# A change to a kernel

A Trainium2 kernel in Tile. Each change is traced through the code before it is run; then its result is given, and at the end why.

## The inputs

From the reference program:

~~~python
D_MODEL = 1024
BATCH = 1
SEQ = 128
DEPTH = 2
DEC_BATCH = 1
DEC_SEQ = 512
PAST_LEN = 256
GRID_W = 64
HEAD_DIM = 64
MIX_WIDTH = D_MODEL
DIFF_WIDTH = MIX_WIDTH // 2
GQA_WIDTH = MIX_WIDTH - DIFF_WIDTH
DIFF_HEADS = DIFF_WIDTH // (2 * HEAD_DIM)
GQA_Q_HEADS = GQA_WIDTH // HEAD_DIM
GQA_KV_HEADS = 2
GQA_REP = GQA_Q_HEADS // GQA_KV_HEADS
DIFF_QK_COLS = 2 * DIFF_HEADS * HEAD_DIM
DIFF_V_COLS = DIFF_HEADS * 2 * HEAD_DIM
GQA_Q_COLS = GQA_Q_HEADS * HEAD_DIM
GQA_KV_COLS = GQA_KV_HEADS * HEAD_DIM
IN_COLS = 2 * DIFF_QK_COLS + DIFF_V_COLS + GQA_Q_COLS + 2 * GQA_KV_COLS
IN_SPLITS = (DIFF_QK_COLS,
             2 * DIFF_QK_COLS,
             2 * DIFF_QK_COLS + DIFF_V_COLS,
             2 * DIFF_QK_COLS + DIFF_V_COLS + GQA_Q_COLS,
             2 * DIFF_QK_COLS + DIFF_V_COLS + GQA_Q_COLS + GQA_KV_COLS)
FFN_HIDDEN = ((8 * D_MODEL + 3 * 256 - 1) // (3 * 256)) * 256
Q_BLOCK = 128
ROPE_THETA = 10000.0
EPS = 1e-6
~~~

The reference program's inputs, by name, type and shape:

~~~text
x_prompt: float32 [1, 128, 1024]
x_sample: float32 [1, 512, 1024]
cache_diff_k: float32 [1, 2, 256, 4, 2, 64]
cache_diff_v: float32 [1, 2, 256, 4, 128]
cache_gqa_k: float32 [1, 2, 256, 2, 64]
cache_gqa_v: float32 [1, 2, 256, 2, 64]
c: float32 [1, 1024]
c_ctx: float32 [1024]
w_mod: float32 [2, 1024, 6144]
b_mod: float32 [2, 6144]
norm_attn: float32 [2, 1024]
w_in: float32 [2, 1024, 2304]
q_norm_a: float32 [2, 64]
k_norm_a: float32 [2, 64]
lambda_q1: float32 [2, 64]
lambda_k1: float32 [2, 64]
lambda_q2: float32 [2, 64]
lambda_k2: float32 [2, 64]
subln: float32 [2, 128]
q_norm_b: float32 [2, 64]
k_norm_b: float32 [2, 64]
w_out: float32 [2, 1024, 1024]
norm_ffn: float32 [2, 1024]
w_gate_up: float32 [2, 1024, 5632]
w_down: float32 [2, 2816, 1024]
~~~

## The kernel

This version passes the check below. Parts that the changes do not touch are left out, as marked.

~~~python
import math
import numpy as np
import concourse.bacc as bacc
import concourse.bass as bass
import concourse.tile as tile
from concourse import mybir
from concourse.bass_utils import run_bass_kernel_spmd
from concourse.masks import make_identity
F32 = mybir.dt.float32
F32R = mybir.dt.float32r
I32 = mybir.dt.int32
AF = mybir.ActivationFunctionType
ALU = mybir.AluOpType
AX = mybir.AxisListType
PSUM = bass.MemoryType.PSUM
P = 128
D = 1024
KC = D // P
DEPTH = 2
SEQ = 128
DEC = 512
NT = SEQ + DEC
NTILE = NT // P
PAST = 256
HID = 2816
# ... lines 26 to 28 left out
HALF = NT // 2
NKEY = DEC + SEQ + PAST
CTX0 = DEC
OLD0 = DEC + SEQ
PARTS = (8, 8, 6)
class Net:
    def __init__(self, nc, tc, ins, outs, pools):
        self.nc, self.tc, self.ins, self.outs = nc, tc, ins, outs
        self.sb, self.ps = pools
    def t(self, shape, tag, dt=F32, bufs=1):
        return self.sb.tile(shape, dt, tag=tag, name=tag, bufs=bufs)
    def S(self):
        return self.ps.tile([P, 1024], F32, tag="S", name="S", bufs=3)
    def mm(self):
        return self.ps.tile([P, 512], F32, tag="mm", name="mm", bufs=2)
    def acc2(self):
        s = self.S()
        return s, s[:, 0:HALF], s[:, 512:512 + HALF]
    def split(self, hi, lo, src, bias=None):
        nc = self.nc
        if bias is None:
            nc.scalar.activation(hi, src, AF.Copy)
            nc.vector.tensor_tensor(lo, src, hi.bitcast(F32), ALU.subtract)
        else:
            nc.scalar.activation(hi, src, AF.Identity, bias=bias)
            nc.vector.scalar_tensor_tensor(lo, src, bias, hi.bitcast(F32), ALU.add, ALU.subtract)
    def rsqrt(self, out, src, scale, n):
# ... lines 56 to 59 left out
        v.tensor_scalar(a, src, scale, EPS, ALU.mult, ALU.add)
        v.tensor_scalar(b.bitcast(I32), a.bitcast(I32), 1, None, ALU.logical_shift_right)
        v.tensor_scalar(c.bitcast(I32), b.bitcast(I32), -1, 0x5F3759DF, ALU.mult, ALU.add)
        for i in range(3):
            v.scalar_tensor_tensor(b, c, -0.5, a, ALU.mult, ALU.mult)
            v.tensor_tensor(b, b, c, ALU.mult)
            v.scalar_tensor_tensor(out if i == 2 else c, b, 1.5, c, ALU.add, ALU.mult)
    def setup(self):
        nc, ins = self.nc, self.ins
        self.ident = self.t([P, P], "ident")
        make_identity(nc, self.ident)
# ... lines 71 to 74 left out
        for l in range(DEPTH):
            r = self.t([P, P], "rows", bufs=2)
            nc.vector.memset(r, 0.0)
            nc.sync.dma_start(r[0:48], ins["b_mod"][l].rearrange("(r c) -> r c", c=P))
            nc.sync.dma_start(r[48:56], ins["norm_attn"][l].rearrange("(r c) -> r c", c=P))
            nc.sync.dma_start(r[56:64], ins["norm_ffn"][l].rearrange("(r c) -> r c", c=P))
            nc.sync.dma_start(r[64:65], ins["subln"][l:l + 1])
            if l == 0:
                nc.sync.dma_start(r[72:80], ins["c"].rearrange("o (r c) -> (o r) c", c=P))
                nc.sync.dma_start(r[80:88], ins["c_ctx"].rearrange("(r c) -> r c", c=P))
            self.rows.append(r)
        self.vec, self.modT = [], []
        for l in range(DEPTH):
            pt = self.mm()
            nc.tensor.transpose(pt[:, 0:P], self.rows[l], self.ident)
            v = self.t([P, 96], "vec", bufs=2)
            nc.vector.tensor_copy(v, pt[:, 0:96])
            self.vec.append(v)
            self.modT.append(self.t([P, 48, 2], "modT", bufs=2))
# ... lines 94 to 97 left out
    def setup_layers(self):
        nc, ins = self.nc, self.ins
        nc.sync.dma_start(self.rope, ins["rope"].rearrange("(t p) d -> p t d", p=P))
        self.gain, self.nlam = [], []
        for l in range(DEPTH):
            g = self.t([P, 4, HD], "gain", bufs=2)
            for i, n in enumerate(("q_norm_a", "k_norm_a", "q_norm_b", "k_norm_b")):
                nc.sync.dma_start(g[:, i], ins[n][l].partition_broadcast(P))
            lv = self.t([P, 4, HD], "P", bufs=3)
            for i, n in enumerate(("lambda_q1", "lambda_q2", "lambda_k1", "lambda_k2")):
                nc.sync.dma_start(lv[:, i], ins[n][l].partition_broadcast(P))
            for i in (0, 2):
                nc.vector.tensor_scalar(g[:, i], g[:, i], HD ** -0.5, None, ALU.mult)
            self.gain.append(g)
            s = self.t([P, 2], "lams", bufs=1)
            nc.vector.tensor_tensor(lv[:, 0:2], lv[:, 0:2], lv[:, 2:4], ALU.mult)
            nc.vector.tensor_reduce(s, lv[:, 0:2], AX.X, ALU.add)
            nc.scalar.activation(s, s, AF.Exp)
            lam = self.t([P, 1], "lam", bufs=2)
            init = 0.8 - 0.6 * math.exp(-0.3 * l)
            nc.vector.scalar_tensor_tensor(lam, s[:, 0:1], init, s[:, 1:2], ALU.add, ALU.subtract)
            self.nlam.append(lam)
            nc.vector.tensor_scalar(self.vec[l][:, 64:65], self.vec[l][:, 64:65], 1.0 - init, None, ALU.mult)
    def load_x(self):
        nc, ins = self.nc, self.ins
        self.xT = [self.t([P, NT], f"x{k}") for k in range(KC)]
        halves = {}
        for h in range(2):
            for t in range(NTILE):
                xt = self.t([P, 512], f"k{h * NTILE + t}")
                src = ins["x_prompt"][0] if t == 0 else ins["x_sample"][0, (t - 1) * P:t * P]
                nc.sync.dma_start(xt, src[:, h * 512:(h + 1) * 512])
                halves[h, t] = xt
        self.stat_begin()
        for k in range(KC):
            ps = self.S()
            for t in range(NTILE):
                nc.tensor.transpose(ps[:, t * P:(t + 1) * P], halves[k // 4, t][:, (k % 4) * P:(k % 4 + 1) * P],
# ... lines 136 to 160 stand in the diff
        m = self.t([P, 512], "P", bufs=3)
        nc.vector.tensor_copy(m, acc)
        pt = self.mm()
        for i in range(4):
            nc.tensor.transpose(pt[:, i * P:(i + 1) * P], m[:, i * P:(i + 1) * P], self.ident)
        for c in range(2):
            src = pt.rearrange("p (i j c) -> p j i c", i=4, j=4)[:, :, :, c]
            dst = self.modT[l][:, 16 * g:16 * g + 16, c].rearrange("p (j i) -> p j i", i=4)
            bias = self.vec[l][:, 16 * g:16 * g + 16].rearrange("p (j i) -> p j i", i=4)
            nc.vector.tensor_tensor(dst, src, bias, ALU.add)
        yield
    def m(self, l, which, k, c):
        return self.modT[l][:, which * KC + k, c:c + 1]
    def stat_begin(self):
        self.ssq = self.t([P, NT], "PT", bufs=2)
    def stat_add(self, k):
# ... lines 177 to 179 left out
        else:
            sq = self.t([P, NT], "P", bufs=3)
            nc.scalar.activation(sq, self.xT[k], AF.Square)
            nc.vector.tensor_tensor(self.ssq, self.ssq, sq, ALU.add)
    def scale_vec(self, l, which):
        nc = self.nc
        a = self.t([P, KC, 2], "A", bufs=2)
        off = 48 if which == 0 else 56
        mo = 8 if which == 0 else 32
        for c in range(2):
            nc.vector.scalar_tensor_tensor(a[:, :, c], self.modT[l][:, mo:mo + KC, c], 1.0,
                                           self.vec[l][:, off:off + KC], ALU.add, ALU.mult)
        return a
    def norm(self, l, which):
        nc = self.nc
        a = self.scale_vec(l, which)
        sh = 0 if which == 0 else 3
        st = self.mm()
        for t in range(NTILE):
            nc.tensor.matmul(st[:, t:t + 1], lhsT=self.ssq[:, t * P:(t + 1) * P], rhs=self.ones, start=True, stop=True)
        r = self.t([P, NTILE], "rstd", bufs=2)
        self.rsqrt(r, st[:, 0:NTILE], 1.0 / D, NTILE)
        rb = self.S()
        for t in range(NTILE):
            nc.tensor.matmul(rb[:, t * P:(t + 1) * P], lhsT=r[:, t:t + 1].broadcast_to([P, P]), rhs=self.ident,
                             start=True, stop=True)
        hi = [self.t([P, NT], f"hi{k}", F32R) for k in range(KC)]
        lo = [self.t([P, NT], f"lo{k}", F32R) for k in range(KC)]
        segs = ((0, P, 1), (P, HALF, 0), (HALF, NT, 0))
        for s, e, c in segs:
            for k in range(KC):
                tmp = self.t([P, NT], "Q", bufs=6)[:, 0:e - s]
                nc.vector.scalar_tensor_tensor(tmp, self.xT[k][:, s:e], a[:, k, c:c + 1], rb[:, s:e],
                                               ALU.mult, ALU.mult)
                self.split(hi[k][:, s:e], lo[k][:, s:e], tmp, bias=self.m(l, sh, k, c))
        return hi, lo
    def wstream(self):
        ins = self.ins
        specs = []
        def rows(w):
            return lambda c0, n: lambda raw: [(raw[:, :, 0:n], w[:, c0:c0 + n].rearrange("(k p) c -> p k c", p=P))]
        for l in range(DEPTH):
            w = ins["w_in"][l]
            for b in self.blocks:
                c0 = b[1]
                key = ("in", l, c0)
                if b[0] == "qb":
                    r0 = b[2]
                    def load(raw, w=w, r0=r0):
                        out = []
                        for r in range(2):
                            for g in range(2):
                                c = 1536 + g * 256 + (r0 + r) * HD
                                out.append((raw[:, :, (2 * r + g) * HD:(2 * r + g + 1) * HD],
                                            w[:, c:c + HD].rearrange("(k p) c -> p k c", p=P)))
                        return out
                else:
                    load = rows(w)(c0, 256)
                for i in range(2):
                    specs.append((key, KC, load, (slice(4 * i, 4 * i + 4), slice(0, 256)), [4, 256]))
            w = ins["w_out"][l]
            for c0 in range(0, D, 256):
                def load(raw, w=w, c0=c0):
                    out = [(raw[:, 0:4, :], w[0:512, c0:c0 + 256].rearrange("(k p) c -> p k c", p=P))]
                    for g in range(2):
                        out.append((raw[g * 64:(g + 1) * 64, 4:8, :],
                                    w[512 + g * 256:512 + (g + 1) * 256, c0:c0 + 256].rearrange("(r p) c -> p r c", p=HD)))
                    return out
                for i in range(2):
                    specs.append((("out", l, c0), KC, load, (slice(0, KC), slice(i * P, (i + 1) * P)), [KC, P]))
            j0 = 0
            for n in PARTS:
                w = ins["w_gate_up"][l]
                for j in range(j0, j0 + n, 2):
                    for i in range(2):
                        for u in range(2):
                            c0 = u * HID + j * P
                            specs.append((("gu", l, c0), KC, rows(w)(c0, 256),
                                          (slice(0, KC), slice(i * P, (i + 1) * P)), [KC, P]))
                w = ins["w_down"][l][j0 * P:(j0 + n) * P]
                for c0 in range(0, D, 256):
                    for i in range(2):
                        specs.append((("dn", l, j0, c0), n, rows(w)(c0, 256),
                                      (slice(0, n), slice(i * P, (i + 1) * P)), [n, P]))
# ... lines 264 to 266 left out
    def w_load(self, upto):
        while self.loaded < min(upto, len(self.specs)):
            key, n, load, sl, shape = self.specs[self.loaded]
            if key not in self.raws:
                raw = self.t([P, 2048], "raw", bufs=2)
                v = raw.rearrange("p (k c) -> p k c", c=256)[:, 0:n]
                for dst, src in load(v):
                    self.nc.sync.dma_start(dst, src)
                self.raws[key] = v
            self.loaded += 1
    def w_prep(self, upto):
        upto = min(upto, len(self.specs))
        while self.prepped < upto:
            i = self.prepped
            self.w_load(i + 1)
            key, n, load, sl, shape = self.specs[i]
            src = self.raws[key][:, sl[0], sl[1]]
            hi = self.t([P, 1024], "whi", F32R, bufs=4).rearrange("p (k c) -> p k c", c=shape[1])[:, 0:shape[0]]
            lo = self.t([P, 1024], "wlo", F32R, bufs=4).rearrange("p (k c) -> p k c", c=shape[1])[:, 0:shape[0]]
            self.split(hi, lo, src)
            self.wt[i] = (hi, lo)
            self.prepped += 1
    def w_next(self, ahead=2):
        i = self.pos
        self.w_prep(i + 1 + ahead)
        self.pos += 1
        return self.wt.pop(i)
    def prod(self, out, pairs):
        n = len(pairs)
        for i, ((lh, ll), (rh, rl)) in enumerate(pairs):
            self.nc.tensor.matmul(out, lhsT=lh, rhs=rh, start=(i == 0), stop=False)
            self.nc.tensor.matmul(out, lhsT=lh, rhs=rl, start=False, stop=False)
# ... lines 299 to 316 stand in the diff
        w = [self.w_next(0 if final else 2), self.w_next(0 if final else 2)]
        dst = []
        if kind in ("qa", "qb"):
            pr0 = arg if kind == "qa" else arg + 4
            dst = [self.t([P, NTILE, P], f"q{pr0 + i}") for i in range(2)]
            self.q.update({pr0 + i: dst[i] for i in range(2)})
        elif kind == "ka":
            dst = [self.t([P, NTILE, P], "Q", bufs=6) for i in range(2)]
        elif kind == "kv":
            dst = [self.t([P, NTILE, P], "Q", bufs=6)]
        nh = 2 * len(dst)
        ss = self.t([P, NTILE * 4], "ss", bufs=2)[:, 0:NTILE * nh] if nh else None
        for t0, nt in ((0, 2), (2, 2), (4, 1)):
            ps = self.S() if nt == 2 else self.mm()
            for i in range(nt):
                tt = (t0 + i) * P
# ... lines 333 to 338 stand in the diff
                continue
            for i, d in enumerate(dst):
                nc.scalar.activation(d[:, t0:t0 + nt, :], pv[:, :, i * P:(i + 1) * P], AF.Copy)
            if kind == "kv":
                nc.scalar.activation(self.V[:, t0:t0 + nt, 512:640], pv[:, :, P:2 * P], AF.Copy)
            sq = self.t([P, 2, 256], "P", bufs=3)[:, 0:nt, 0:nh * HD]
            nc.scalar.activation(sq, pv[:, :, 0:nh * HD], AF.Square)
# ... lines 346 to 356 stand in the diff
                                                      self.V[:, 0, 0:512]))
            return
        nh = 2 * len(dst)
        r = self.t([P, NTILE * 4], "rq", bufs=2)[:, 0:NTILE * nh]
        self.rsqrt(r, ss, 1.0 / HD, NTILE * nh)
        r = r.rearrange("p (t h) -> p t h", t=NTILE)
        gi = {"qa": 0, "ka": 1, "qb": 2, "kv": 3}[kind]
        for i, d in enumerate(dst):
            self.finish_heads(l, d, r[:, :, 2 * i:2 * i + 2], gi)
            pr = arg + i
            if kind == "ka":
                late.append(lambda d=d, pr=pr: nc.sync.dma_start(
                    outs["dk"][0, l, :, pr].rearrange("s c d -> s (c d)"), d[:, 0]))
            elif kind == "kv":
                late.append(lambda d=d: nc.sync.dma_start(outs["gk"][0, l].rearrange("s h d -> s (h d)"), d[:, 0]))
                late.append(lambda: nc.sync.dma_start(outs["gv"][0, l].rearrange("s h d -> s (h d)"),
                                                      self.V[:, 0, 512:640]))
            if kind in ("ka", "kv"):
                self.stack_keys(l, pr, d)
    def finish_heads(self, l, d, r, gi):
        nc = self.nc
        v = d.rearrange("p t (h e) -> p t h e", e=HD)
        nc.vector.tensor_tensor(v, v, r.unsqueeze(3).broadcast_to([P, NTILE, 2, HD]), ALU.mult)
        f = d.rearrange("p t (h e) -> p (t h) e", e=HD)
        nc.gpsimd.tensor_tensor(f, f, self.gain[l][:, gi:gi + 1].broadcast_to([P, 2 * NTILE, HD]), ALU.mult)
        lat = v[:, 1:NTILE]
# ... lines 383 to 385 left out
        for a in range(2):
            s = sin[:, :, a * hh:(a + 1) * hh].unsqueeze(2).broadcast_to([P, 4, 2, hh])
            nc.gpsimd.tensor_tensor(tmp[:, :, :, a * hh:(a + 1) * hh], lat[:, :, :, (1 - a) * hh:(2 - a) * hh], s,
                                    ALU.mult)
        nc.vector.tensor_tensor(lat, lat, cos.unsqueeze(2).broadcast_to([P, 4, 2, HD]), ALU.mult)
        nc.vector.tensor_tensor(lat, lat, tmp, ALU.add)
    def load_cache(self, l):
        nc, ins = self.nc, self.ins
        self.q = {}
        self.V = self.t([P, NTILE + 2, 640], "V")
        self.ks, self.ck = {}, {}
        for pr in range(5):
            ck = self.t([P, 2, P], f"q{pr + 3}")
            old = ins["cache_diff_k"][0, l, :, pr] if pr < 4 else ins["cache_gqa_k"][0, l]
            nc.sync.dma_start(ck, old.rearrange("(t p) a d -> p t (a d)", p=P))
            self.ck[pr] = ck
        nc.sync.dma_start(self.V[:, NTILE:, 0:512], ins["cache_diff_v"][0, l].rearrange("(t p) h d -> p t (h d)", p=P))
        nc.sync.dma_start(self.V[:, NTILE:, 512:640], ins["cache_gqa_v"][0, l].rearrange("(t p) h d -> p t (h d)", p=P))
    def stack_keys(self, l, pr, d):
        nc = self.nc
        ka = self.t([P, NKEY], f"k{2 * pr}", F32R)
        kb = self.t([P, NKEY], f"k{2 * pr + 1}", F32R)
        self.ks[pr] = (ka, kb)
        ck = self.ck[pr]
        ps = self.S()
        tiles = [d[:, t] for t in range(1, NTILE)] + [d[:, 0]] + [ck[:, t] for t in range(2)]
        for i, src in enumerate(tiles):
            nc.tensor.transpose(ps[:, i * P:(i + 1) * P], src, self.ident)
        src = ps[:, 0:NKEY]
        nc.scalar.activation(ka[0:64], src[0:64], AF.Copy)
# ... lines 416 to 530 stand in the diff
        hi, lo = mix
        st = self.S()
        for h in range(4):
            o = self.q[h].rearrange("p t c -> p (t c)")
            sq = self.t([P, NT], "P", bufs=3)
            nc.scalar.activation(sq, o, AF.Square)
            for t in range(NTILE):
                c = h * NTILE + t
                nc.tensor.matmul(st[:, c:c + 1], lhsT=sq[:, t * P:(t + 1) * P], rhs=self.ones, start=True, stop=True)
        r = self.t([P, 4 * NTILE], "rsub", bufs=1)
        self.rsqrt(r, st[:, 0:4 * NTILE], 1.0 / P, 4 * NTILE)
        for h in range(4):
            yield
            o = self.q[h].rearrange("p t c -> p (t c)")
            rb = self.S()
            for t in range(NTILE):
                c = h * NTILE + t
                nc.tensor.matmul(rb[:, t * P:(t + 1) * P], lhsT=r[:, c:c + 1].broadcast_to([P, P]), rhs=self.ident,
# ... lines 549 to 555 stand in the diff
            self.stat_begin()
        for mb in range(KC):
            w = self.w_next()
            s, a0, a1 = self.acc2()
            for out, c in ((a0, 0), (a1, HALF)):
                self.prod(out, [((w[0][:, k], w[1][:, k]), (hi[k][:, c:c + HALF], lo[k][:, c:c + HALF]))
                                for k in range(n)])
            x = self.xT[mb]
            for b, e, c, src in ((0, P, 1, a0[:, 0:P]), (P, HALF, 0, a0[:, P:HALF]), (HALF, NT, 0, a1)):
# ... lines 565 to 571 stand in the diff
            ahi = [None] * n
            alo = [None] * n
            for j in range(n):
                wg = self.w_next()
                g, g0, g1 = self.acc2()
                for out, c in ((g0, 0), (g1, HALF)):
                    self.prod(out, [((wg[0][:, k], wg[1][:, k]), (hi[k][:, c:c + HALF], lo[k][:, c:c + HALF]))
                                    for k in range(KC)])
                sg = self.t([P, 2, HALF], "P", bufs=3)
                nc.scalar.activation(sg, g.rearrange("p (t c) -> p t c", c=512)[:, :, 0:HALF], AF.Silu)
                wu = self.w_next()
                u, u0, u1 = self.acc2()
                for out, c in ((u0, 0), (u1, HALF)):
                    self.prod(out, [((wu[0][:, k], wu[1][:, k]), (hi[k][:, c:c + HALF], lo[k][:, c:c + HALF]))
                                    for k in range(KC)])
                nc.vector.tensor_tensor(sg, u.rearrange("p (t c) -> p t c", c=512)[:, :, 0:HALF], sg, ALU.mult)
# ... lines 588 to 594 stand in the diff
            ps = self.S()
            for t in range(NTILE):
                nc.tensor.transpose(ps[:, t * P:(t + 1) * P], self.xT[k][:, t * P:(t + 1) * P], self.ident)
            o = self.t([P, NTILE, P], "Q", bufs=6)
            src = ps[:, 0:NT].rearrange("p (t c) -> p t c", c=P)
            if k % 2:
                nc.vector.tensor_copy(o, src)
            else:
                nc.scalar.copy(o, src)
            nc.sync.dma_start(self.outs["yp"][0][:, k * P:(k + 1) * P], o[:, 0])
            nc.sync.dma_start(self.outs["ys"][0][:, k * P:(k + 1) * P].rearrange("(t p) c -> p t c", p=P), o[:, 1:])
    def run(self):
# ... lines 607 to 621 stand in the diff
        "subln", "q_norm_b", "k_norm_b", "w_out", "norm_ffn", "w_gate_up", "w_down")
_OUTS = (("yp", (1, SEQ, D)), ("ys", (1, DEC, D)), ("dk", (1, DEPTH, SEQ, 4, 2, HD)), ("dv", (1, DEPTH, SEQ, 4, 2 * HD)),
         ("gk", (1, DEPTH, SEQ, 2, HD)), ("gv", (1, DEPTH, SEQ, 2, HD)))
def rope_table():
    t = np.arange(DEC)
    freqs = np.float32(10000.0) ** (-np.arange(0, HD // 2, 2, dtype=np.float32) / np.float32(HD // 2))
    row = (t // GRID_W).astype(np.float32)[:, None] * freqs
    col = (t % GRID_W).astype(np.float32)[:, None] * freqs
    ang = np.concatenate([row, col], axis=-1).astype(np.float32)
    c, s = np.cos(ang), np.sin(ang)
    return np.ascontiguousarray(np.concatenate([c, c, -s, s], axis=-1).astype(np.float32))
def kernel(**inputs):
    nc = bacc.Bacc("TRN2", target_bir_lowering=False, num_devices=1, dynamic_dma_scratch_size=1024)
    arrays, ins, outs = {}, {}, {}
    for name in _INS + ("rope",):
        a = rope_table() if name == "rope" else np.ascontiguousarray(inputs[name])
        arrays["in_" + name] = a
        ins[name] = nc.dram_tensor("in_" + name, a.shape, mybir.dt.from_np(a.dtype), kind="ExternalInput").ap()
    for name, shape in _OUTS:
        outs[name] = nc.dram_tensor("out_" + name, shape, F32, kind="ExternalOutput").ap()
    with tile.TileContext(nc, schedule_with_timeline_sim=True) as tc:
        with tc.tile_pool(name="sb", bufs=1) as sb, tc.tile_pool(name="ps", bufs=1, space=PSUM) as ps:
            Net(nc, tc, ins, outs, (sb, ps)).run()
    r = run_bass_kernel_spmd(nc, [arrays], core_ids=[0])
    got = r.results[0]
    return tuple(got["out_" + name] for name, _ in _OUTS)
~~~

## The check

Each version is built for the chip and then run in the instruction-level simulator with its race detector on. The run must end, and the outputs must be finite and agree with the reference within bounds. A version can fail by a data race, a semaphore race, a deadlock, NaN or inf, wrong values, a read of memory that it has not written, or a refusal by the build. The simulator fills memory that was never written with NaN and refuses most reads of bytes that still belong to an earlier tile. Tile gives a tile its slot at its first write; tiles of one tag take their slots in the order in which the code first writes them, while other ready work may be reordered; a deadlock over slots is found when the kernel is built. The race detector takes semaphore waits and drains, with what follows from them, as order. Queue order serves between TensorE's matmuls and transposes, except in the row-tile case below; on another engine it does not order a compute instruction's write after an earlier compute instruction's read, whatever the distance. It also counts as data races, when nothing orders them, two engines on one PSUM bank and 32-partition quadrant, reads included; two matmuls from different row tiles of one tiling mode into one bank and quadrant; and two Pool instructions in which different Q7 cores both read or both write the same 16 partitions, the cores being counted from each operand's start partition. A wait on an engine's compute instruction covers its earlier compute instructions. Most reads of SBUF or PSUM bytes last written under another tensor's name are refused, padding included.

## Change 1, to the kernel above

~~~diff
--- before.py
+++ after.py
@@ -136,25 +136,28 @@
                                     self.ident)
             nc.vector.tensor_copy(self.xT[k], ps[:, 0:NT])
             self.stat_add(k)
-    def mod(self, l, g, wide):
-        nc = self.nc
-        w = self.ins["w_mod"]
+    def mod(self, l, g, place):
+        nc = self.nc
         acc = self.mm()
         for k in range(KC):
-            src = w[l, k * P:(k + 1) * P, g * 2048:(g + 1) * 2048]
-            if wide and k % 2:
-                parts = [self.t([P, 1024], tag, bufs=4) for tag in ("whi", "wlo")]
-            else:
-                raw = self.t([P, 2048], "raw", bufs=2)
-                parts = [raw[:, 0:1024], raw[:, 1024:2048]]
-            if wide and k % 2:
-                for i in range(2):
-                    nc.sync.dma_start(parts[i], src[:, i * 1024:(i + 1) * 1024])
-            else:
-                nc.sync.dma_start(raw, src)
+            src = self.ins["w_mod"][l, k * P:(k + 1) * P, g * 2048:(g + 1) * 2048]
+            if place == "Q":
+                dst = [self.t([P, 512], "Q", bufs=6) for _ in range(4)]
+            elif place == "V":
+                if k == g == 0:
+                    self.ring = self.t([P, 2, 2048], "V")
+                dst = [self.ring[:, k % 2]]
+            elif k % 2:
+                dst = [self.t([P, 1024], tag, bufs=4) for tag in ("whi", "wlo")]
+            else:
+                dst = [self.t([P, 2048], "raw", bufs=2)]
+            n = 2048 // len(dst)
+            for i, d in enumerate(dst):
+                nc.sync.dma_start(d, src[:, i * n:(i + 1) * n])
             for j in range(4):
+                c = j * 512
                 nc.tensor.matmul(acc[32 * j:32 * j + 32, :], lhsT=self.cT[:, k, :],
-                                 rhs=parts[j // 2][:, (j % 2) * 512:(j % 2 + 1) * 512],
+                                 rhs=dst[c // n][:, c % n:c % n + 512],
                                  start=(k == 0), stop=(k == KC - 1), tile_position=(0, 32 * j))
             if k < KC - 1:
                 yield
@@ -299,18 +302,19 @@
             self.nc.tensor.matmul(out, lhsT=ll, rhs=rh, start=False, stop=(i == n - 1))
     blocks = (("ka", 512, 0), ("ka", 768, 2), ("kv", 2048, 4), ("va", 1024, 0), ("va", 1280, 256),
               ("qa", 0, 0), ("qa", 256, 2), ("qb", 1536, 0), ("qb", 1792, 2))
-    def project(self, l, h):
+    def project(self, l, h, side):
         self.load_cache(l)
-        post, late = None, []
+        left, self.late = [], []
+        n = len(self.blocks)
         for i, block in enumerate(self.blocks):
-            done = self.project_block(l, h, block, i == len(self.blocks) - 1)
-            if post:
-                self.project_post(l, late, *post)
-            post = done
-        self.project_post(l, late, *post)
-        for f in late:
-            f()
-    def project_block(self, l, h, block, final):
+            if i == n - 1:
+                self.Q = {0: self.stack([self.q[0][:, t] for t in range(1, NTILE)])}
+            done = self.project_block(l, h, block, i == n - 1, side if i > 2 else [])
+            left.append(done)
+            if i and i < n - 1:
+                self.project_post(l, *left.pop(0))
+        return left
+    def project_block(self, l, h, block, final, side):
         nc = self.nc
         hi, lo = h
         kind, c0, arg = block
@@ -333,6 +337,7 @@
                 self.prod(ps[:, i * 512:i * 512 + 256],
                           [((hi[k][:, tt:tt + P], lo[k][:, tt:tt + P]),
                             (w[k // 4][0][:, k % 4], w[k // 4][1][:, k % 4])) for k in range(KC)])
+            self.step(side)
             pv = ps.rearrange("p (t c) -> p t c", c=512)[:, 0:nt]
             if kind == "va":
                 nc.scalar.activation(self.V[:, t0:t0 + nt, arg:arg + 256], pv[:, :, 0:256], AF.Copy)
@@ -346,11 +351,22 @@
             nc.vector.tensor_reduce(ss.rearrange("p (t h) -> p t h", t=NTILE)[:, t0:t0 + nt],
                                     sq.rearrange("p t (h d) -> p t h d", d=HD), AX.X, ALU.add)
         return kind, arg, dst, ss
-    def project_post(self, l, late, kind, arg, dst, ss):
+    def flush(self):
+        for f in self.late:
+            f()
+        self.late.clear()
+    @staticmethod
+    def step(side):
+        while side:
+            try:
+                next(side[0])
+                return
+            except StopIteration:
+                side.pop(0)
+    def project_post(self, l, kind, arg, dst, ss):
         nc, outs = self.nc, self.outs
-        for f in late:
-            f()
-        late.clear()
+        self.flush()
+        late = self.late
         if kind == "va":
             if arg:
                 late.append(lambda: nc.sync.dma_start(outs["dv"][0, l].rearrange("s h d -> s (h d)"),
@@ -416,115 +432,175 @@
         nc.scalar.activation(kb[64:128], src[64:128], AF.Copy)
         nc.vector.tensor_tensor(ka[64:128], src[0:64], ka[0:64].bitcast(F32), ALU.subtract)
         nc.vector.tensor_tensor(kb[0:64], src[64:128], kb[64:128].bitcast(F32), ALU.subtract)
-    def scores(self, Q, j, ks, t):
-        nc = self.nc
-        Qd, Ql = Q[j], Q[2]
+    def stack(self, tiles):
+        nc = self.nc
+        ps = self.mm()
+        for i, src in enumerate(tiles):
+            nc.tensor.transpose(ps[:, i * P:(i + 1) * P], src, self.ident)
+        Q = [self.t([P, 512], "Q", F32R, bufs=6) for _ in range(3)]
+        for j in range(2):
+            own, other = slice(64 * j, 64 * j + 64), slice(64 - 64 * j, 128 - 64 * j)
+            nc.scalar.activation(Q[j][own], ps[own], AF.Copy)
+            nc.vector.tensor_tensor(Q[2][own], ps[own], Q[j][own].bitcast(F32), ALU.subtract)
+            nc.sync.dma_start(Q[j][other].bitcast(F32), Q[j][own].bitcast(F32))
+        return Q
+    def dots(self, out, Q, j, cols, keys, k0):
+        nc = self.nc
+        n = out.shape[1]
+        own = slice(64 * j, 64 * j + 64)
+        nc.tensor.matmul(out, lhsT=Q[j][:, cols], rhs=keys[:, k0:k0 + n], start=True, stop=False)
+        nc.tensor.matmul(out, lhsT=Q[2][own, cols], rhs=keys[own, k0:k0 + n], start=False, stop=True)
+    def scores(self, pr, t):
+        nc = self.nc
+        n = DEC + PAST
+        out = []
+        for j in range(2):
+            s = self.S()
+            keys = self.ks[min(pr, 4)][j]
+            cols = slice((t - 1) * P, t * P)
+            self.dots(s[:, 0:DEC], self.Q[pr], j, cols, keys, 0)
+            self.dots(s[:, DEC:n], self.Q[pr], j, cols, keys, OLD0)
+            mx = self.t([P, 1], "mx", bufs=8)
+            nc.vector.tensor_reduce(mx, s[:, 0:n], AX.X, ALU.max, negate=True)
+            p = (self.t([P, 1024], "whi", bufs=4) if j == 0 else self.t([P, n], "P", bufs=3))[:, 0:n]
+            den = self.t([P, 1], "den", bufs=8)
+            nc.scalar.activation(p, s[:, 0:n], AF.Exp, bias=mx, accum_out=den)
+            r = self.t([P, 1], "rden", bufs=8)
+            nc.vector.reciprocal(r, den)
+            out.append((p, r))
+        return out
+    def scores_ctx(self, Q, pairs):
+        nc = self.nc
         s = self.S()
-        n = P if t == 0 else DEC + PAST
-        cols = slice(t * P, (t + 1) * P)
-        regs = ((0, P, CTX0),) if t == 0 else ((0, DEC, 0), (DEC, DEC + PAST, OLD0))
-        kk = ks[j]
-        for a, b, k0 in regs:
-            nc.tensor.matmul(s[:, a:b], lhsT=Qd[:, cols], rhs=kk[:, k0:k0 + b - a], start=True, stop=False)
-            nc.tensor.matmul(s[:, a:b], lhsT=Ql[64 * j:64 * j + 64, cols], rhs=kk[64 * j:64 * j + 64, k0:k0 + b - a],
-                             start=False, stop=True)
-        mx = self.t([P, 1], "mx", bufs=8)
-        nc.vector.tensor_reduce(mx, s[:, 0:n], AX.X, ALU.max, negate=True)
-        p = self.t([P, 1024], "whi", bufs=4)[:, 0:n] if j == 0 else self.t([P, 768], "P", bufs=3)[:, 0:n]
-        den = self.t([P, 1], "den", bufs=8)
-        nc.scalar.activation(p, s[:, 0:n], AF.Exp, bias=mx, accum_out=den)
-        r = self.t([P, 1], "rden", bufs=8)
+        sv = s.rearrange("p (h c) -> p h c", c=P)
+        for i, pr in enumerate(pairs):
+            for j in range(2):
+                self.dots(sv[:, 2 * i + j], Q, j, slice(i * P, (i + 1) * P), self.ks[min(pr, 4)][j], CTX0)
+        mx = self.t([P, 8], "mxc", bufs=1)
+        nc.vector.tensor_reduce(mx, sv, AX.X, ALU.max, negate=True)
+        p = self.t([P, 8, P], "whi", bufs=4)
+        den = self.t([P, 8], "denc", bufs=1)
+        for i in range(8):
+            nc.scalar.activation(p[:, i], sv[:, i], AF.Exp, bias=mx[:, i:i + 1], accum_out=den[:, i:i + 1])
+        r = self.t([P, 8], "rdenc", bufs=1)
         nc.vector.reciprocal(r, den)
         return p, r
-    def stack_queries(self, pr):
-        nc = self.nc
-        ps = self.S()
-        for t in range(NTILE):
-            nc.tensor.transpose(ps[:, t * P:(t + 1) * P], self.q[pr][:, t], self.ident)
-        Q = [self.t([P, NT], "Q", F32R, bufs=6) for _ in range(3)]
-        src = ps[:, 0:NT]
-        for j in range(2):
-            half = src[64 * j:64 * j + 64]
-            nc.scalar.activation(Q[j][64 * j:64 * j + 64], half, AF.Copy)
-            nc.sync.dma_start(Q[j][64 - 64 * j:128 - 64 * j].bitcast(F32), Q[j][64 * j:64 * j + 64].bitcast(F32))
-            nc.vector.tensor_tensor(Q[2][64 * j:64 * j + 64], half, Q[j][64 * j:64 * j + 64].bitcast(F32), ALU.subtract)
-        return Q
-    def weights(self, l, isA, num):
+    def combine(self, l, p0, r0, p1, r1):
+        self.nc.gpsimd.tensor_scalar(p1, p1, r1, self.nlam[l], ALU.mult, ALU.mult)
+        self.nc.vector.scalar_tensor_tensor(p0, p0, r0, p1, ALU.mult, ALU.subtract)
+    def mix_values(self, l, pr, t, num, mix):
         nc = self.nc
         (p0, r0), (p1, r1) = num
+        isA = pr < 4
         if isA:
-            nc.gpsimd.tensor_scalar(p1, p1, r1, self.nlam[l], ALU.mult, ALU.mult)
-            nc.vector.scalar_tensor_tensor(p0, p0, r0, p1, ALU.mult, ALU.subtract)
-            return [p0]
-        nc.gpsimd.tensor_scalar(p0, p0, r0, 1.0, ALU.mult, ALU.mult)
-        nc.gpsimd.tensor_scalar(p1, p1, r1, 1.0, ALU.mult, ALU.mult)
-        return [p0, p1]
-    def mix_values(self, l, pr, t, num, mix):
-        nc = self.nc
-        isA = pr < 4
-        vi = [0] if t == 0 else list(range(1, NTILE + 2))
-        n = len(vi) * P
+            self.combine(l, p0, r0, p1, r1)
+            ws = [p0]
+        else:
+            nc.gpsimd.tensor_scalar(p0, p0, r0, 1.0, ALU.mult, ALU.mult)
+            nc.gpsimd.tensor_scalar(p1, p1, r1, 1.0, ALU.mult, ALU.mult)
+            ws = [p0, p1]
         pts = []
-        for j, p in enumerate(self.weights(l, isA, num)):
-            if t or not j:
-                ps = self.S()
-            c0 = 0 if t else j * P
-            for i in range(len(vi)):
-                nc.tensor.transpose(ps[:, c0 + i * P:c0 + (i + 1) * P], p[:, i * P:(i + 1) * P], self.ident)
-            pt = self.t([P, 1024], "wlo", bufs=4)[:, 0:n]
+        nk = NTILE + 1
+        for j, p in enumerate(ws):
+            ps = self.S()
+            for i in range(nk):
+                nc.tensor.transpose(ps[:, i * P:(i + 1) * P], p[:, i * P:(i + 1) * P], self.ident)
+            pt = self.t([P, 1024], "wlo", bufs=4)[:, 0:nk * P]
             if j:
-                nc.vector.tensor_copy(pt, ps[:, c0:c0 + n])
-            else:
-                nc.scalar.activation(pt, ps[:, c0:c0 + n], AF.Copy)
+                nc.vector.tensor_copy(pt, ps[:, 0:nk * P])
+            else:
+                nc.scalar.activation(pt, ps[:, 0:nk * P], AF.Copy)
             pts.append(pt)
         if t == 1:
             self.o = self.mm()
-        o = self.o[:, (t - 1) * P:t * P] if t else ps[:, 512:512 + P]
-        for i, v in enumerate(vi):
-            first, last = i == 0, i == len(vi) - 1
+        o = self.o[:, (t - 1) * P:t * P]
+        for i in range(nk):
+            first, last = i == 0, i == nk - 1
             if isA:
-                nc.tensor.matmul(o, lhsT=self.V[:, v, pr * P:(pr + 1) * P], rhs=pts[0][:, i * P:(i + 1) * P],
+                nc.tensor.matmul(o, lhsT=self.V[:, i + 1, pr * P:(pr + 1) * P], rhs=pts[0][:, i * P:(i + 1) * P],
                                  start=first, stop=last)
             else:
                 for j in range(2):
-                    nc.tensor.matmul(o[64 * j:64 * j + 64], lhsT=self.V[:, v, 512 + 64 * j:576 + 64 * j],
+                    nc.tensor.matmul(o[64 * j:64 * j + 64], lhsT=self.V[:, i + 1, 512 + 64 * j:576 + 64 * j],
                                      rhs=pts[j][:, i * P:(i + 1) * P], start=first, stop=last,
                                      tile_position=(0, 64 * j))
-        if t in (0, 4):
-            cols = slice(P, NT) if t else slice(0, P)
-            src = self.o if t else o
+        if t == 4:
             if isA:
-                nc.vector.tensor_copy(self.q[pr].rearrange("p t c -> p (t c)")[:, cols], src)
-            else:
-                self.split(mix[0][pr][:, cols], mix[1][pr][:, cols], src)
-    def attention(self, l):
+                nc.vector.tensor_copy(self.q[pr].rearrange("p t c -> p (t c)")[:, P:NT], self.o)
+            else:
+                self.split(mix[0][pr][:, P:NT], mix[1][pr][:, P:NT], self.o)
+    def mix_ctx(self, l, pairs, num, mix):
+        nc = self.nc
+        p, r = num
+        isA = pairs[0] < 4
+        if isA:
+            for i in range(4):
+                a, b = 2 * i, 2 * i + 1
+                self.combine(l, p[:, a], r[:, a:a + 1], p[:, b], r[:, b:b + 1])
+            ws = [p[:, 2 * i] for i in range(4)]
+        else:
+            nc.gpsimd.tensor_tensor(p, p, r.unsqueeze(2).broadcast_to([P, 8, P]), ALU.mult)
+            ws = [p[:, i] for i in range(8)]
+        ps = self.S()
+        for i, w in enumerate(ws):
+            nc.tensor.transpose(ps[:, i * P:(i + 1) * P], w, self.ident)
+        pt = self.t([P, 8, P], "wlo", bufs=4)
+        n = len(ws)
+        nc.scalar.activation(pt[:, 0:n], ps[:, 0:n * P].rearrange("p (h c) -> p h c", c=P), AF.Copy)
+        o = self.S()
+        for i, pr in enumerate(pairs):
+            oc = o[:, i * P:(i + 1) * P]
+            if isA:
+                nc.tensor.matmul(oc, lhsT=self.V[:, 0, pr * P:(pr + 1) * P], rhs=pt[:, i], start=True, stop=True)
+            else:
+                for j in range(2):
+                    nc.tensor.matmul(oc[64 * j:64 * j + 64], lhsT=self.V[:, 0, 512 + 64 * j:576 + 64 * j],
+                                     rhs=pt[:, 2 * i + j], start=True, stop=True, tile_position=(0, 64 * j))
+        for i, pr in enumerate(pairs):
+            oc = o[:, i * P:(i + 1) * P]
+            if isA:
+                nc.vector.tensor_copy(self.q[pr][:, 0], oc)
+            else:
+                self.split(mix[0][pr][:, 0:P], mix[1][pr][:, 0:P], oc)
+    def attention(self, l, left):
         mix = ([self.t([P, NT], f"hi{k}", F32R) for k in range(KC)],
                [self.t([P, NT], f"lo{k}", F32R) for k in range(KC)])
-        units = [(pr, t) for pr in range(8) for t in (1, 2, 3, 4, 0)]
-        side = [self.mod(l, 1, False), self.mod(l, 2, False)]
-        if l + 1 < DEPTH:
-            side.append(self.mod(l + 1, 0, False))
+        groups = [0, "A", 1, 2, 3, 4, "B", 5, 6, 7]
+        members = {"A": (0, 1, 2, 3), "B": (4, 5, 6, 7)}
+        units = []
+        for g in groups:
+            units += [(g, 0)] if g in members else [(g, t) for t in (1, 2, 3, 4)]
         norm = self.subln(l, mix)
-        Q = {0: self.stack_queries(0)}
         queue = []
-        for u, (pr, t) in enumerate(units):
-            ks = self.ks[pr if pr < 4 else 4]
-            queue.append((pr, t, [self.scores(Q[pr], j, ks, t) for j in range(2)]))
-            if t == 2 and pr < 7:
-                Q[pr + 1] = self.stack_queries(pr + 1)
+        def finish():
+            g, t, num = queue.pop(0)
+            if g in members:
+                self.mix_ctx(l, members[g], num, mix)
+            else:
+                self.mix_values(l, g, t, num, mix)
+        for u, (g, t) in enumerate(units):
+            if g in members:
+                queue.append((g, t, self.scores_ctx(self.Q.pop(g), members[g])))
+            else:
+                queue.append((g, t, self.scores(g, t)))
+            if t in (0, 2):
+                i = groups.index(g) + 1
+                if i < len(groups):
+                    n = groups[i]
+                    self.Q[n] = self.stack([self.q[pr][:, 0] for pr in members[n]] if n in members else
+                                           [self.q[n][:, t] for t in range(1, NTILE)])
+            if left and u % 2:
+                self.project_post(l, *left.pop(0))
             if len(queue) > 2:
-                a, b, num = queue.pop(0)
-                self.mix_values(l, a, b, num, mix)
-            if u >= 22:
+                finish()
+            if u == 5:
+                self.flush()
+            if u >= 20:
                 next(norm, None)
-            while side:
-                if next(side[0], self) is not self:
-                    break
-                side.pop(0)
-            if not side and u > 32:
+            if u > 28:
                 self.w_load(self.pos + 4)
-        for a, b, num in queue:
-            self.mix_values(l, a, b, num, mix)
+        while queue:
+            finish()
         return mix
     def subln(self, l, mix):
         nc = self.nc
@@ -549,7 +625,7 @@
                                  start=True, stop=True)
             nc.vector.scalar_tensor_tensor(o, o, self.vec[l][:, 64:65], rb[:, 0:NT], ALU.mult, ALU.mult)
             self.split(hi[h], lo[h], o)
-    def residual(self, l, act, which, n, last):
+    def residual(self, l, act, which, n, last, side=()):
         nc = self.nc
         hi, lo = act
         if last:
@@ -565,7 +641,8 @@
                 nc.vector.scalar_tensor_tensor(x[:, b:e], src, self.m(l, which, mb, c), x[:, b:e], ALU.mult, ALU.add)
             if last:
                 self.stat_add(mb)
-    def ffn(self, l, h):
+            self.step(side)
+    def ffn(self, l, h, side):
         nc = self.nc
         hi, lo = h
         for pi, n in enumerate(PARTS):
@@ -588,7 +665,8 @@
                 ahi[j] = self.t([P, NT], f"k{j}", F32R)
                 alo[j] = self.t([P, NT], f"q{j}", F32R)
                 self.split(ahi[j], alo[j], sg.rearrange("p t c -> p (t c)"))
-            self.residual(l, (ahi, alo), 5, n, pi == len(PARTS) - 1 and l < DEPTH - 1)
+                self.step(side)
+            self.residual(l, (ahi, alo), 5, n, pi == len(PARTS) - 1 and l < DEPTH - 1, side)
     def store(self):
         nc = self.nc
         for k in range(KC):
@@ -607,15 +685,19 @@
         self.wstream()
         self.setup()
         self.load_x()
-        for _ in self.mod(0, 0, True):
+        for _ in self.mod(0, 0, "start"):
             pass
         self.setup_layers()
         for l in range(DEPTH):
             self.w_prep(self.pos + 2)
-            self.project(l, self.norm(l, 0))
-            mix = self.attention(l)
+            side = [] if l else [self.mod(l, 1, "Q"), self.mod(l, 2, "Q")]
+            left = self.project(l, self.norm(l, 0), side)
+            mix = self.attention(l, left)
             self.residual(l, mix, 2, KC, True)
-            self.ffn(l, self.norm(l, 1))
+            side = [self.mod(l + 1, g, "V") for g in range(3)] if l + 1 < DEPTH else []
+            self.ffn(l, self.norm(l, 1), side)
+            while side:
+                self.step(side)
         self.store()
 _INS = ("x_prompt", "x_sample", "cache_diff_k", "cache_diff_v", "cache_gqa_k", "cache_gqa_v", "c", "c_ctx", "w_mod",
         "b_mod", "norm_attn", "w_in", "q_norm_a", "k_norm_a", "lambda_q1", "lambda_k1", "lambda_q2", "lambda_k2",
~~~

### Trace

1. Hunks in order.
- `mod`: weight staging chosen by `place`: tag "Q" (4×[P,512], bufs=6), a ring under tag "V" ([P,2,2048]), or whi/wlo/raw. `acc` stays on "mm" (bufs=2).
- `project`: pair 0 is stacked before the last block; blocks 7 and 8 are post-processed later (`left`); `side` is stepped from block 3.
- `project_block`: `self.step(side)` after each token group's `prod`.
- `flush`, `step`, `project_post`: `late` becomes `self.late`.
- `stack` (mm tile, three "Q" F32R tiles, SBUF DMA with `.bitcast(F32)`), `dots`, `scores`, `scores_ctx`, `mix_ctx`: the context tile is batched in groups A and B; new tags mxc, denc, rdenc.
- `attention`: 34 units; norm from u=20; `w_load` from u=29.
- `residual`, `ffn`: step `side`.
- `run`: layer 0 mods 1 and 2 go into projection, layer 1 mods into the FFN.

2. Mod indexing. "Q": n=512, `dst[j][:, 0:512]`. "V": n=2048, `dst[0][:, c:c+512]`. whi/wlo: n=1024, index c//1024. All match `src`. The four column tiles of `acc` are separate quadrants, each with its own `start` at k=0.

3. Steps in projection, layer 0. Blocks 3 to 8 give 18 steps. Each generator yields 7 times plus once after the tail, 8 in all: mod 1 takes steps 1-8 (tail at block 5, step 2), mod 2 steps 9-16 (tail at block 8, step 1).

4. "mm" slots in projection. Do `acc` and the (4,1) group deadlock?
- Block 3: acc1 takes slot A, ps(4,1) slot B, released by the V copy.
- Block 4: ps in B again.
- Block 5: step 2 copies acc1 to `m`, pt takes B; ps(4,1) takes either; step 3 writes acc2 at k=0, with acc1 already released.
- Blocks 6 and 7: acc2 plus one ps.
- Before block 8: `stack` needs one slot beside acc2 and releases it after its activations and subtracts. Step 1 copies acc2 before pt is written.
At most two tiles are live at once, and every release comes earlier in program order.

5. "Q" slots (6). ka blocks hold 2 each, with posts lagging one block; kv holds 1. At block 3 the kv `d` is live until post(2) and its late `gk` DMA, flushed in post(3) after block 4. During blocks 3-4: d (1) plus 4 mod tiles, each freed by its own matmul, gives 5; the next k rolls through freed slots. The tag of `tmp` in `finish_heads` is left out. At block 8, `stack` holds 3 long-lived tiles, and mod 2 has k=7 left (steps 9-15 cover k=0..6). It needs 4 tiles with 3 free: the fourth DMA waits for matmul j=0, which needs only `dst[0]`. That matmul precedes on PE, so the count resolves without a cycle.

6. "Q" in attention. u=0: Q0; u=1 stacks QA (6 live). u=4 (A, t=0) stacks Q1 after Q0's last scores at u=3. u=6 stacks Q2 after QA's read at u=4. Pattern holds to u=27 (stack 7). If `tmp` sits on "Q", posts at u=1 and u=3 would meet six live tiles; those lines are left out.

7. Readiness of q. Pairs 0-1 are posted after block 6 and pairs 2-3 after block 7, so stack(0) and stack(A) read finished tiles. Block 7 (q4,q5) is posted at u=1, block 8 (q6,q7) at u=3; first read of q4 is at u=14, of group B at u=18. "ss" bufs=2: blocks 7 and 8 are both live; block 6's was released at its post. q3..q7 replace `ck`, read by `stack_keys` earlier.

8. Overwrites of q. Group A's finish (u=6) writes `q[pr][:,0]`, read by stack(A) at u=1. Pair g's finish writes columns P:NT after its stack. Units: pair 3 is u=13-16, finished by u=18; `subln` starts at u=20 and needs five `next` calls, done by u=24.

9. "mm" in attention. `self.o` lives from finish(g,1) to finish(g,4); one `stack` tile sits beside it. At u=1 no `o` exists; at u=4 o0 is live (u=2..5) plus the stack. Two slots suffice. `mix_ctx` uses "S".

10. PSUM in `scores_ctx`. Four regions share a bank; each group completes (start, then stop) before the next start clears bits, and data stays. Row tiles: for j=0 the second matmul uses rows 0-63, for j=1 rows 64-127, both 64-row mode into the same bank, for example regions 0 and 1 of bank 0, with a 128-row matmul between them. In the old `scores`, each j had its own S tile, so row tile 0 and row tile 64 never shared one tile. Now `sv[:, 2*i+j]` puts `Q[2][0:64]` into columns 0:128 and `Q[2][64:128]` into columns 128:256 of one bank, all 128 partitions. The Trainium skill, "PSUM — Partial Sum Buffer", states that different row tiles cannot access one bank at once and software must synchronise them. The two matmuls write disjoint columns, and no engine other than PE lies between them. Does a wait order them? A wait from which the earlier matmul's completion follows, or an explicit drain, is needed; the waits they carry for `Q[2]` are on its DVE producer. `Q[2][64:128]` depends on transposes that precede both. To the check the intervening full-array matmul gives these two queue order only, which it does not accept between row tiles of one tiling mode in one bank and quadrant. This is a bank conflict at u=4 of layer 0, on every schedule.

11. Operand legality in `scores_ctx`. `accum_out=den[:, i:i+1]` and `bias=mx[:, i:i+1]` are [P,1] fp32. GpSimd in `combine` and `mix_ctx` touches SBUF only, from partition 0. `combine` on slices of one `p`: Pool writes `p[:, b]`, DVE reads it, a tracked dependency. The GQA matmuls in `mix_ctx` are column tiles at partitions 0 and 64, K=128, as in the old code; those may share a bank.

12. whi slots (4): `p` for j=0 with queue depth 3, plus group p. Block 8 uses `w_next(0)`, so no prepped weights linger. Three live at most before a finish.

13. FFN side. Steps: 22 j plus 24 residual = 46, for 24 needed. The ring takes tag "V" after attention's last read and the late DMAs, flushed at posts. Its 16384 B is below V's 7×640×4 = 17920 B. Mods 1 and 2 reuse `self.ring`, written by DMA before each read. "mm" holds only `acc` and pt here. Layer 1's V waits on the ring's last matmul. mxc, denc and rdenc add under 200 B.

14. Weighing. Slot counts close on the printed lines, with `tmp`'s tag unseen. The one fault is step 10: two 64-row-mode matmuls from different row tiles into one bank and quadrant, with no ordering wait. The forecast is a data race reported in `scores_ctx`.

Verdict before the run: it fails with a data race (chance of passing: 22 in 100).

### Result

The version failed with a data race.

~~~text
PsumBankConflict: PSUM bank conflict (core 0): PE WRITE(S_2466) and the earlier PE WRITE(S_2466) both use PSUM bank 4, partitions 0-31, and nothing orders them: the earlier instruction is PE instruction #1339 and engine PE is only synchronized with PE instructions through #1323. PSUM collision: two Tensor Engine matmuls from different row tiles (stationary operands at SBUF partitions 0 and 64, tiling mode 64x128) write the same PSUM bank quadrant (partitions 0-127 and 0-127) without ordering. The PE array runs different row tiles of one tiling mode concurrently; on trn2 this is NRT error 1004 (PSUM_COLLISION) at 4 or more fp32 columns per matmul and silently wrong sums at 1-2 columns.
Prior Instruction I-2468 :  PE Matmult out=[dt.float32@S_2466_set:[[1024, 128], [1, 128]]] in=[dt.float32r@k0_800_set+512:[[896, 64], [1, 128]], dt.float32r@Q_2316_set:[[512, 64], [1, 128]]] start_tensor_calc=False stop_tensor_calc=True tile_size=(64, 128) tile_position=(0, 0) 
Current Instruction I-2470 :  PE Matmult out=[dt.float32@S_2466_set+128:[[1024, 128], [1, 128]]] in=[dt.float32r@k1_801_set+57856:[[896, 64], [1, 128]], dt.float32r@Q_2316_set+32768:[[512, 64], [1, 128]]] start_tensor_calc=False stop_tensor_calc=True tile_size=(64, 128) tile_position=(64, 0) 
~~~

## Trying a fix

Step 10 found this fault: I-2468, tile position (0, 0), and I-2470, (64, 0), write S_2466 at columns 0 and 128, both in bank 4. Grouping `sv` by `j` gives each row tile its own bank; `mix_ctx` must index accordingly.

~~~diff
--- before.py
+++ after.py
@@ -476,5 +476,5 @@
         for i, pr in enumerate(pairs):
             for j in range(2):
-                self.dots(sv[:, 2 * i + j], Q, j, slice(i * P, (i + 1) * P), self.ks[min(pr, 4)][j], CTX0)
+                self.dots(sv[:, 4 * j + i], Q, j, slice(i * P, (i + 1) * P), self.ks[min(pr, 4)][j], CTX0)
         mx = self.t([P, 8], "mxc", bufs=1)
         nc.vector.tensor_reduce(mx, sv, AX.X, ALU.max, negate=True)
@@ -536,7 +536,7 @@
         if isA:
             for i in range(4):
-                a, b = 2 * i, 2 * i + 1
+                a, b = i, 4 + i
                 self.combine(l, p[:, a], r[:, a:a + 1], p[:, b], r[:, b:b + 1])
-            ws = [p[:, 2 * i] for i in range(4)]
+            ws = [p[:, i] for i in range(4)]
         else:
             nc.gpsimd.tensor_tensor(p, p, r.unsqueeze(2).broadcast_to([P, 8, P]), ALU.mult)
@@ -556,5 +556,5 @@
                 for j in range(2):
                     nc.tensor.matmul(oc[64 * j:64 * j + 64], lhsT=self.V[:, 0, 512 + 64 * j:576 + 64 * j],
-                                     rhs=pt[:, 2 * i + j], start=True, stop=True, tile_position=(0, 64 * j))
+                                     rhs=pt[:, 4 * j + i], start=True, stop=True, tile_position=(0, 64 * j))
         for i, pr in enumerate(pairs):
             oc = o[:, i * P:(i + 1) * P]
~~~

Columns 0-511 take only row tile 0 and columns 512-1023 only row tile 64, so each bank sees one 64-row tile. Tiles, slots and instruction counts stay as built. The index moves in `combine`, `ws` and the GQA product agree with the new order. What remains is a later fault hidden behind the first, in group B, the mod ring or layer 1; the printed lines show none. Chance of passing: 85 in 100.

The patched version passed the check.

The run confirms that separating the 64-row matmuls by bank cures the conflict and that the index changes in `mix_ctx` agree; the patched version was not run on a chip. The forecast's "Columns 0-511 take only row tile 0 and columns 512-1023 only row tile 64" is false: the first matmul of `dots` also writes to both ranges with all 128 rows. The patch adds no wait and gives up nothing of the change. No other printed place needs mending.

## Why change 1 failed

The Trainium skill, "PSUM — Partial Sum Buffer", lets row tiles share no bank at the same time and leaves their order to software; queue order does not supply it. Before the change, a separate `self.S()` per `j` kept the two halves in different banks. Overlap at 128 columns would give error 1004 on a chip; whether the 128-row matmul between the two prevents it there was not run.

The trace in hindsight. Step 10 decided it, with the right cause and the pair that the message names. Step 5 is false in one count: "During blocks 3-4: d (1) plus 4 mod tiles ... gives 5". Block 1's two `d` tiles stay live until their `dk` DMAs are flushed in post(2), after block 3. Block 3 thus holds 3 `d` tiles, leaving 3 slots for 4 mod tiles; they roll through as in block 8, so the conclusion stands. Step 6 miscounts u=3: `self.scores(g, t)` reads Q0 for the last time before that unit's `project_post`, so only the post at u=1 could meet six live tiles. Steps 5 and 6 left the tag of `tmp` open. The patched version keeps those lines and passes, which settles that no slot deadlock arises. The trace named no second fault, and the run showed none.

To carry over. When a change packs several matmul outputs into one PSUM tile, map each column range to its 512-column bank and check that matmuls of one tiling mode whose operands start at different partitions (here the 64-row tiles at 0 and 64) never write one bank and 32-partition quadrant without a wait or an explicit drain between them.
